# A change to a kernel

A Trainium2 kernel in raw Bass. Each change is traced through the code before it is run; then its result is given, and at the end why.

## The inputs

From the reference program:

~~~python
D_MODEL = 1024
BATCH = 1
SEQ = 512
DEPTH = 1
NORM_EPS = 1e-6
N_MOD = 6
RW_HEADS = 8
RW_HEAD_DIM = 64
RW_WIDTH = RW_HEADS * RW_HEAD_DIM
RW_DECAY_LORA = 64
RW_AAA_LORA = 64
RW_GATE_LORA = 128
RW_GN_EPS = 64e-5
RW_COLS = 3 * RW_WIDTH + RW_DECAY_LORA + RW_AAA_LORA + RW_GATE_LORA
NSA_HEADS = 8
NSA_KV_GROUPS = 2
NSA_HPG = NSA_HEADS // NSA_KV_GROUPS
NSA_HEAD_DIM = 64
NSA_WIDTH = NSA_HEADS * NSA_HEAD_DIM
NSA_KV_WIDTH = NSA_KV_GROUPS * NSA_HEAD_DIM
NSA_N_BRANCH = 3
NSA_COLS = NSA_WIDTH + 6 * NSA_KV_WIDTH + NSA_N_BRANCH * NSA_HEADS
CMP_LEN = 32
CMP_STRIDE = 16
CMP_RATIO = CMP_LEN // CMP_STRIDE
CMP_HIDDEN = 256
SEL_BLK = 64
SEL_RATIO = SEL_BLK // CMP_STRIDE
SEL_TOPN = 16
WINDOW = 512
Q_BLK = 128
ROPE_THETA = 10000.0
MASK_NEG = -1e30
SEL_FORCE = 1e9
N_BRANCHES = 2
MERGE_COLS = N_BRANCHES * D_MODEL
IN_COLS = RW_COLS + NSA_COLS + MERGE_COLS
N_EXPERT_GROUPS = 4
EXPERTS_PER_GROUP = 8
N_EXPERTS = N_EXPERT_GROUPS * EXPERTS_PER_GROUP
~~~

The reference program's inputs, by name, type and shape:

~~~text
x: float32 [1, 512, 1024]
c: float32 [1, 1024]
w_ada: float32 [1, 1024, 6144]
b_ada: float32 [1, 6144]
norm_mix_g: float32 [1, 1024]
w_in: float32 [1, 1024, 5144]
rwkv_mu: float32 [1, 1792]
rwkv_w0: float32 [1, 512]
rwkv_w2: float32 [1, 64, 512]
rwkv_a0: float32 [1, 512]
rwkv_a2: float32 [1, 64, 512]
rwkv_g2: float32 [1, 128, 512]
rwkv_kk: float32 [1, 512]
rwkv_ka: float32 [1, 512]
rwkv_rk: float32 [1, 8, 64]
rwkv_ln_w: float32 [1, 512]
rwkv_ln_b: float32 [1, 512]
cmp_pe_k: float32 [1, 32, 64]
cmp_w1_k: float32 [1, 2048, 256]
cmp_w2_k: float32 [1, 256, 64]
cmp_pe_v: float32 [1, 32, 64]
cmp_w1_v: float32 [1, 2048, 256]
cmp_w2_v: float32 [1, 256, 64]
p_rwkv: float32 [1, 512, 1024]
p_nsa: float32 [1, 512, 1024]
w_out: float32 [1, 1024, 1024]
norm_ffn_g: float32 [1, 1024]
w_router_grp: float32 [1, 1024, 4]
b_router_grp: float32 [1, 4]
w_router_exp: float32 [1, 1024, 32]
b_router_exp: float32 [1, 32]
moe_w_gate: float32 [1, 32, 1024, 512]
moe_w_up: float32 [1, 32, 1024, 512]
moe_w_down: float32 [1, 32, 512, 1024]
norm_final_g: float32 [1024]
~~~

## The kernel

This version passes the check below. Parts that the changes do not touch are left out, as marked.

~~~python
from contextlib import ExitStack
import numpy as np
import concourse.bass as bass
from concourse import mybir
P = 128
D = 1024
T = 512
NT = T // P
KD = D // P
RW = 512
HEADS = 8
HD = 64
# ... lines 13 to 21 left out
NG = 4
# ... lines 23 to 38 left out
def constants():
# ... lines 40 to 48 left out
        same = (i[:, None] % HD // (2 * m)) == (half_of[None, :] // (2 * m))
        parts[f"lvl{n}"] = same & (i[:, None] % (2 * m) < m) & (half_of[None, :] % (2 * m) >= m)
    parts["lvlid"] = i[:, None] % HD == half_of[None, :]
# ... lines 52 to 77 left out
    at, cols, n, common = {}, [], 0, 0
    for k in sorted(parts, key=late):
        at[k] = (n, n + parts[k].shape[1])
# ... lines 81 to 120 left out
def build(nc, A, out):
    consts_np, at, NC = constants()
    units = stream_units(A)
    index = {name: n for n, (name, _) in enumerate(units)}
# ... lines 125 to 127 left out
    for n, (_, parts) in enumerate(units):
# ... lines 129 to 134 left out
    with ExitStack() as top:
        stage_sems = []
        def sem(name):
            stage_sems.append(nc.alloc_semaphore(name))
            return stage_sems[-1]
# ... lines 140 to 148 left out
        more = []
# ... lines 150 to 153 left out
        ps = top.enter_context(nc.psum_tensor("ps", [P, 8, 512], F32))
# ... lines 155 to 162 left out
        s_const = sem("s_const")
# ... lines 164 to 189 left out
        def norm_mod(ctx, tag, src, u, uT, g_row, junk, shift, scale, keep_rows):
            s_sq, s_sc, s_rt, s_u, s_uT, s_ev, s_row = (sem(f"{tag}_{x}") for x in
# ... lines 192 to 229 left out
            def evacuate(eng, i):
                for b in range(2):
                    eng.wait_ge(s_uT, 2 * i + b + 1)
                    eng.activation(uT[:, 4 * b:4 * b + 4, P * i:P * i + P],
                                   ps[:, (2 * i + b) % 4, :].rearrange("p (k t) -> p k t", k=4),
                                   ACT.Copy).then_inc(s_ev, 1)
# ... lines 236 to 303 left out
        s_c, s_h, s_small = sem("s_c"), sem("s_h"), sem("s_small")
        s_csig, s_dve, s_bf, s_par, s_parT = sem("s_csig"), sem("s_dve"), sem("s_bf"), sem("s_par"), sem("s_parT")
        s_acc, s_modp, s_mod, s_zp, s_ze, s_zbz, s_shift = (sem(f"s_{x}") for x in
            "acc modp mod zp ze zbz shift".split())
        c_ld, c_pe, c_kc, c_blk, c_g1, c_th, c_h, c_kT, c_dve, c_v0 = (
            sem(f"c_{n}") for n in "ld pe kc blk g1 th h kT dve v0".split())
        s_gd = [sem(f"s_gd{n}") for n in range(2)]
        (w_ld, w_th, w_kk, w_sq, w_ss, w_lp, w_e, w_rk, w_use, w_b, w_A, w_rn, w_pool, w_job,
         w_jobA, w_jobD) = (
            sem(f"w_{n}") for n in "ld th kk sq ss lp e rk use b A rn pool job jobA jobD".split())
# ... lines 314 to 323 left out
        last_of = {u: n for n, (_, u, _, _) in enumerate(ztiles) if u}
# ... lines 325 to 335 left out
        job_at = {(kind, c): k for k, (_, kind, c) in enumerate(jobs)}
        by_act = [sum(kind in "HVWAU" for _, kind, _ in jobs[:k + 1]) for k in range(len(jobs))]
        by_dve = [sum(kind in "SBPKC" for _, kind, _ in jobs[:k + 1]) for k in range(len(jobs))]
        def jobs_after(n, kinds):
            return [(k, kind, c) for k, (at_, kind, c) in enumerate(jobs) if at_ == n and kind in kinds]
        def side(k):
            return ps[:, 6 + k % 2, :]
        scan_at, outs_at, exp_at = ({a: c for c, a in enumerate(t)} for t in
                                    ((18, 20, 22, 28), (19, 21, 23, 29), (18, 20, 22, 28)))
        with nc.Block() as block:
# ... lines 346 to 364 left out
            def _(pool):
# ... lines 366 to 381 left out
                for n, name in enumerate(("k", "v")):
# ... lines 383 to 404 left out
                for i in range(NT):
                    pool.wait_ge(s_ze, 21 + i)
                    for b in range(2):
# ... lines 408 to 411 left out
                        cos = C("cos")[:, 32 * i:32 * i + 32].unsqueeze(1).to_broadcast([P, 4, 32])
                        sin = C("sin")[:, 32 * i:32 * i + 32].unsqueeze(1).to_broadcast([P, 4, 32])
# ... lines 414 to 420 left out
                for n in range(2):
                    for half in range(2):
                        for g in range(2):
                            src = kc2[:, n, g, :].rearrange("p (m r x) -> p r m x", r=8, x=2)
                            link(pool.tensor_tensor(blk[n][:, 8 * half:8 * half + 8, g, :],
                                                    src[:, :, half:half + NCMP, 0],
                                                    peT[:, n, 8 * half:8 * half + 8].unsqueeze(2)
                                                    .to_broadcast([P, 8, NCMP]), ALU.add))
# ... lines 429 to 431 left out
            def _(act):
# ... lines 433 to 439 left out
                for u in range(4):
                    act.wait_ge(s_modp, u + 1)
                    act.activation(mod[:, u // 2, 512 * (u % 2):512 * (u % 2) + 512], ps[:, 4 + u % 2, :],
                                   ACT.Copy).then_inc(s_mod, 1)
                act.wait_ge(s_parT, 1)
                act.activation(par[:, :], ps[:, 6, 0:34], ACT.Copy).then_inc(s_mod, 1)
# ... lines 446 to 448 left out
                for n, (kind, _, i, _) in enumerate(ztiles):
# ... lines 450 to 471 left out
                    act.activation(dst, src, ACT.Sigmoid if kind == "zg" else ACT.Copy).then_inc(s_ze, 1)
# ... lines 473 to 492 left out
                    for k, kind, c in jobs_after(n, "HVWA"):
# ... lines 494 to 496 left out
                        elif kind == "V":
                            act.activation(vt[:, :, P * c:P * c + P], side(k).rearrange("p (i d) -> p i d", i=NT),
                                           ACT.Copy).then_inc(w_jobA, 1)
# ... lines 500 to 519 left out
                    for u in ada_later[n]:
                        act.wait_ge(s_modp, u + 1)
                        act.activation(mod[:, u // 2, 512 * (u % 2):512 * (u % 2) + 512], ps[:, 4 + u % 2, :],
                                       ACT.Copy).then_inc(s_mod, 1)
# ... lines 524 to 527 left out
            def _(dve):
# ... lines 529 to 556 left out
                def scan_and_key(c):
# ... lines 558 to 565 left out
                    link(dve.tensor_tensor(lp[:, :, 1:], cum, mid.to_broadcast([P, NT, P]), ALU.subtract))
# ... lines 567 to 569 left out
                    t0, t1 = zd[:, 0:T], tmp[:, c % 2, :]
# ... lines 571 to 574 left out
                    dve.scalar_tensor_tensor(t1, rT[:, c, :], par[:, 30 + c:31 + c], kT_[:, c, :], ALU.mult, ALU.mult)\
# ... lines 576 to 587 left out
                def compressed_hidden(k, c):
# ... lines 589 to 601 left out
                    else:
# ... lines 603 to 605 left out
                        for t in range(2):
                            dve.tensor_copy(hidv[:, t, :, :, 0:NCMP], h3v[:, t, :, :].unsqueeze(2)
                                            .to_broadcast([P, 2, 4, NCMP])).then_inc(c_h, 1)
# ... lines 609 to 617 left out
                for n in range(len(ztiles) + 1):
# ... lines 619 to 656 left out
                    if zg0 + 4 <= n < zg0 + 4 + NT:
# ... lines 658 to 663 left out
                        cos = C("cos")[:, 32 * m:32 * m + 32].unsqueeze(1).to_broadcast([P, 16, 32])
                        sin = C("sin")[:, 32 * m:32 * m + 32].unsqueeze(1).to_broadcast([P, 16, 32])
# ... lines 666 to 670 left out
            def _(pe):
                pe.wait_ge(s_const, 16)
                pe.wait_ge(s_c, 32)
                def spread_mod(u):
# ... lines 675 to 682 left out
                    pe.matmul(ps[:, 4 + u % 2, :], C("ident")[0:12, u:u + 1].to_broadcast([12, P]), bada[:, :],
# ... lines 684 to 744 left out
                for n, (kind, name, i, c0) in enumerate(ztiles):
# ... lines 746 to 799 left out
        (a_bf, a_qT, a_q, a_kT, a_k, a_sc, a_dve, a_cad, a_csub, a_cex, a_cp, a_cT, a_cTe, a_S, a_mx, a_ex, a_rc, a_scl, a_TR,
         a_evD, a_evA, a_PV, a_o, a_oe) = (
            sem(f"a_{n}") for n in ("bf qT q kT k sc dve cad csub cex cp cT cTe S mx ex rc scl TR "
                                    "evD evA PV o oe").split())
# ... lines 804 to 809 left out
        with nc.Block() as block:
# ... lines 811 to 825 left out
            def _(dve):
# ... lines 827 to 829 left out
                for g in range(2):
                    gt = gate[:, :, :].rearrange("p i (h b) -> p i h b", b=3)[:, :, 4 * g:4 * g + 4, 0]
                    link(dve.tensor_tensor(gseen[:, g, :, :], gt, C("cseen").unsqueeze(2).to_broadcast([P, NT, CT]), ALU.mult))
# ... lines 833 to 839 left out
                def compressed(step):
                    for g in range(2):
                        if step == 0:
                            dve.wait_ge(a_sc, 1)
                            mask = C("cmask").rearrange("p (i n) -> p i n", i=NT).unsqueeze(2).to_broadcast([P, NT, CT, 32])
# ... lines 845 to 849 left out
                        elif step == 2:
                            dve.tensor_tensor(rows(g), rows(g), cmx[:, g, :].unsqueeze(2).to_broadcast([P, NT * CT, 32]),
# ... lines 852 to 858 left out
                        elif step == 4:
                            dve.tensor_tensor(rows(g), rows(g), csum[:, g, :].unsqueeze(2).to_broadcast([P, NT * CT, 32]),
# ... lines 861 to 880 left out
            def _(act):
                for i in range(NT):
                    act.wait_ge(a_qT, i + 1)
                    act.activation(qT[:, :, P * i:P * i + P], ps[:, i, :].rearrange("p (j t) -> p j t", j=CT),
                                   ACT.Copy, scale=HD ** -0.5).then_inc(a_q, 1)
                for t in range(NI + LAG + 2):
# ... lines 887 to 900 left out
                    if 0 <= e < NI and e % 2 == 1:
# ... lines 902 to 904 left out
                        act.activation(probT[e % 2][:, :, 0:rows_of(e)], ps[:, 4:6, 0:rows_of(e)], ACT.Copy).then_inc(a_evA, 1)
                    if t == 7:
                        act.wait_ge(a_cT, 1)
                        act.activation(pcT[:, :, :], ps[:, 4:6, :], ACT.Copy).then_inc(a_cTe, 1)
                    o = (t - LAG - 1) // GI - 1
                    if o >= 0 and (t - LAG - 1) % GI == 0:
                        act.wait_ge(a_o, o + 1)
                        act.activation(ynT[:, o, :], ps[:, 6 + o % 2, :], ACT.Copy).then_inc(a_oe, 1)
# ... lines 913 to 982 left out
                        evicted(t - LAG - 1)
                        for g in range(2):
                            for i in range(NT):
                                ins = pe.transpose(ps[:, 4 + g, P * i:P * i + P], pcs[:, g, P * i:P * i + P], ident)
                        ins.then_inc(a_cT, 1)
                        pe.wait_ge(a_cTe, 1)
                    if 0 <= t - LAG < NI:
                        turned(t - LAG)
                    if 0 <= t - LAG - 1:
                        weighted(t - LAG - 1)
        stage2.close()
        attn.close()
        end_stage()
        stage3 = top.enter_context(ExitStack())
        def L8(name):
            a_, b_ = at[name]
            return late[:, a_ - NC:b_ - NC]
        lnw = alloc(stage3, "lnw", [P, RW])
        lnb = alloc(stage3, "lnb", [P, RW])
        g2 = alloc(stage3, "g2", [P, RW])
        zeros = alloc(stage3, "zeros", [P, D])
        yb = alloc(stage3, "yb", [P, RW])
        hm = alloc(stage3, "hm", [P, NT, HEADS])
        hv = alloc(stage3, "hv", [P, NT, HEADS])
        hs_ = alloc(stage3, "hs_", [P, NT, HEADS])
        yc, ysq = zeros[:, 0:RW], zeros[:, RW:D]
        q_ld, q_z, q_yc, q_sq, q_v, q_s, q_yb, q_done = (sem(f"q_{n}") for n in "ld z yc sq v s yb done".split())
        def yr(i):
            return zrT[:, 8:12, P * i:P * i + P]
        def by_head(ap):
            return ap.rearrange("p (h d) -> p h d", d=HD)
        def by_tile(ap):
            return ap.rearrange("p (c t) -> p c t", c=CT)
        def norm_step(dve, link, i, step):
            m_ = hm[:, i, :].rearrange("p (c b) -> p c b", b=2)
            y4 = y[:, i, :, :].rearrange("p c (b d) -> p c b d", b=2)
            if step == 0:
                if i == 0:
                    dve.wait_ge(q_z, 16)
                else:
                    dve.wait_ge(q_done, i)
                link(dve.tensor_reduce(m_, y4, AX, ALU.add))
                link(dve.tensor_scalar(m_, m_, 1.0 / HD, None, ALU.mult))
                dve.tensor_tensor(yc.rearrange("p (c b d) -> p c b d", b=2, d=HD), y4,
                                  m_.unsqueeze(3).to_broadcast([P, CT, 2, HD]), ALU.subtract).then_inc(q_yc, 1)
            elif step == 1:
                dve.wait_ge(q_sq, i + 1)
                link(dve.tensor_reduce(hv[:, i, :], by_head(ysq), AX, ALU.add))
                dve.tensor_scalar(hv[:, i, :], hv[:, i, :], 1.0 / HD, 64e-5, ALU.mult, ALU.add).then_inc(q_v, 1)
            elif step == 2:
                dve.wait_ge(q_s, i + 1)
                link(dve.reciprocal(hs_[:, i, :], hs_[:, i, :]))
                link(dve.tensor_tensor(by_head(yc), by_head(yc), hs_[:, i, :].unsqueeze(2).to_broadcast([P, HEADS, HD]),
                                       ALU.mult))
            elif step == 3:
                dve.wait_ge(q_ld, 48)
                link(dve.tensor_tensor(yc, yc, lnw[:, :], ALU.mult))
            else:
                dve.wait_ge(q_yb, i + 1)
                dve.tensor_tensor(yr(i), by_tile(yc), by_tile(yb[:, :]), ALU.add).then_inc(q_done, 1)
        def norm_square(act, i):
            act.wait_ge(q_yc, i + 1)
            act.activation(ysq, yc, ACT.Square).then_inc(q_sq, 1)
        def norm_root(act, i):
            act.wait_ge(q_v, i + 1)
            act.activation(hs_[:, i, :], hv[:, i, :], ACT.Sqrt).then_inc(q_s, 1)
        def norm_bonus(pool, link, i):
            pool.wait_ge(q_ld, 48)
            if i:
                pool.wait_ge(q_done, i)
            link(pool.tensor_tensor(by_head(yb[:, :]), by_head(vt[:, i, :]),
                                    bonus[:, i, :].unsqueeze(2).to_broadcast([P, HEADS, HD]), ALU.mult))
            pool.tensor_tensor(yb[:, :], yb[:, :], lnb[:, :], ALU.add).then_inc(q_yb, 1)
        chunk = top.enter_context(ExitStack())
        y = rT.rearrange("p c (i t) -> p i c t", i=NT)
        gb = [alloc(chunk, f"gb{q_}", [P, 2, 4, 2, P]) for q_ in range(2)]
        gk = [alloc(chunk, f"gk{q_}", [P, 2, 4, 2, P]) for q_ in range(2)]
        xf = [alloc(chunk, f"xf{q_}", [P, 2, 4, P]) for q_ in range(2)]
        ld, lm, xm, xt, t1 = ([alloc(chunk, f"{n}{q_}", [P, 2, 4, HD]) for q_ in range(2)]
                              for n in ("ld", "lm", "xm", "xt", "t1"))
# ... lines 1063 to 1070 stand in the diff
        NLV = 5
        halves = (slice(0, HD), slice(HD, P))
        def nth(k, q_, n):
            return 2 * NLV * k + 2 * (n - 1) + q_ + 1
        def b_load(c, m, p_):
            return 16 * (c // 2) + 4 * (c % 2) + 2 * m + p_
        def k_load(c, m, p_):
            return b_load(c, m, p_) + 8
        def b_bank(c, m, p_):
            if c < 2:
                return 4 * c + 2 * m + p_
            return (0, 1)[p_] if (c, m) == (3, 0) else (3, 7)[p_]
        def spread8(ap):
# ... lines 1084 to 1089 stand in the diff
                sp.dma_start(lnw[:, :], A["rwkv_ln_w"][0].partition_broadcast(P)).then_inc(q_ld, 16)
                sp.dma_start(lnb[:, :], A["rwkv_ln_b"][0].partition_broadcast(P)).then_inc(q_ld, 16)
                sp.dma_start(g2[:, :], A["rwkv_g2"][0]).then_inc(q_ld, 16)
                sp.wait_ge(q_ld, 48)
            @block.gpsimd
            def _(pool):
                link = Chain(pool, g_pool)
                link(pool.memset(zeros[:, :], 0.0))
                pool.dma_start(y_dram[NPAIR * P:, :].rearrange("(b p) d -> p b d", p=P),
                               zeros[:, :].unsqueeze(1).to_broadcast([P, OVER, D])).then_inc(q_z, 16)
                for q_ in range(2):
                    pool.memset(xf[q_][halves[1], :, :, 0:HD], 0.0).then_inc(g_xf0, 1)
                def level(k, q_, n):
                    if n == 1:
                        c = 2 * k + q_
# ... lines 1105 to 1114 stand in the diff
                        pool.wait_ge(g_t1, nth(k, q_, n - 1))
                    pool.tensor_tensor(lm[q_][:, :, :, :], ld[q_][:, :, :, :], spread8(L8(f"lvl{n}")), ALU.mult)\
                        .then_inc(g_lm, 1)
                for n in range(1, NLV + 1):
                    for q_ in range(2):
                        level(0, q_, n)
                for n in range(1, NLV + 1):
                    for q_ in range(2):
                        level(1, q_, n)
                    if n == 1:
                        norm_bonus(pool, link, 0)
                for i in range(1, NT - 1):
                    norm_bonus(pool, link, i)
            @block.vector
            def _(dve):
                link = Chain(dve, g_dve)
                a_ = at["incl"][0]
                mask = cst[:, a_:a_ + 2 * P].unsqueeze(1).to_broadcast([P, 2, 2 * P])
                def gram_out(dst, load, bank, m, p_):
                    dve.wait_ge(g_gr, load + 1)
                    dve.tensor_tensor(dst[:, p_, 2 * m:2 * m + 2, :, :].rearrange("p j a t -> p j (a t)"),
                                      ps[:, bank, :].rearrange("p (j n) -> p j n", j=2), mask, ALU.mult).then_inc(g_ge, 1)
                def b_out(c, m):
                    for p_ in range(2):
                        gram_out(gb[c % 2], b_load(c, m, p_), b_bank(c, m, p_), m, p_)
                def k_out(c, m):
                    for p_ in range(2):
                        gram_out(gk[c % 2], k_load(c, m, p_), 6 + p_, m, p_)
# ... lines 1143 to 1154 stand in the diff
                    norm_step(dve, link, i, step)
                def w_out(c):
                    dve.wait_ge(g_w, c + 1)
                    for p_ in range(2):
                        link(dve.tensor_copy(wsb.rearrange("p (j b) d -> p b j d", b=2)[:, p_, :, :],
                                             ps[:, 0 + p_, 0:256].rearrange("p (j d) -> p j d", j=4)))
                    dve.sem_inc(g_we, 1)
                def state_out(c):
                    dve.wait_ge(g_s, c + 1)
                    for p_ in range(2):
                        r0 = HD * p_
                        new = ps[r0:r0 + HD, 6, :].rearrange("p (c n) -> p c n", c=CT)[:, :, r0:r0 + HD]
                        st = state[r0:r0 + HD, :, :]
                        if c:
                            link(dve.tensor_tensor(st, st, new, ALU.add))
                            new = st
                        link(dve.tensor_tensor(st, new, carry[r0:r0 + HD, :, c:c + 1].to_broadcast([HD, CT, HD]),
                                               ALU.mult))
                    dve.sem_inc(g_se, 1)
                b_out(0, 0)
                b_out(0, 1)
                b_out(1, 0)
                first_xt(0)
                b_out(1, 1)
                first_xt(1)
                behind = {1: [(0, 0)], 2: [(0, 1)], 3: [(0, 2), (0, 3)], 4: [(0, 4), (1, 0)], 5: [(1, 1)]}
                for k in range(2):
                    for n in range(1, NLV + 1):
                        for q_ in range(2):
                            first_half(q_, k, n)
                        if n < NLV:
                            k_out(2 * k + (n - 1) // 2, (n - 1) % 2)
                        for i, step in behind[n] if k else ():
                            normed(i, step)
# ... lines 1189 to 1195 stand in the diff
                    if k:
                        normed(1, 3)
                        normed(1, 4)
                    state_out(2 * k)
                    w_out(2 * k + 1)
                    if k == 0:
                        dve.wait_ge(g_y, 1)
                        b_out(2, 0)
                        state_out(1)
                        b_out(2, 1)
                        dve.wait_ge(g_y, 2)
                        b_out(3, 0)
                        first_xt(2)
                        b_out(3, 1)
                        first_xt(3)
                for step in range(5):
                    normed(2, step)
            @block.scalar
# ... lines 1214 to 1240 stand in the diff
                        elif k and n in (2, 5):
                            norm_root(act, n // 4)
                    for q_ in range(2):
                        act.wait_ge(g_x2, 2 * k + q_ + 1)
                        act.activation(xf[q_][halves[0], :, :, HD:P], wide8(4 + q_)[halves[0], :, :, :], ACT.Copy)\
                            .then_inc(g_x2e, 1)
                    for c in (2 * k, 2 * k + 1):
                        for m in range(2):
                            act.wait_ge(g_kb, 2 * c + m + 1)
                            act.activation(kb[:, m, :], ps[:, 6 + m, :], ACT.Copy).then_inc(g_kbe, 1)
                        act.wait_ge(g_u, c + 1)
                        act.activation(usb, ps[:, 2, :].rearrange("p (h d) -> p h d", h=HEADS), ACT.Copy).then_inc(g_ue, 1)
                        if c == NT - 1:
                            norm_square(act, c - 1)
                        act.wait_ge(g_y, c + 1)
                        for p_ in range(2):
                            act.activation(y[:, c, :, HD * p_:HD * p_ + HD],
                                           ps[:, 4 + p_, 0:256].rearrange("p (j d) -> p j d", j=4), ACT.Copy)\
                                .then_inc(g_ye, 1)
                        if c == NT - 1:
                            norm_root(act, c - 1)
                        if c == 1:
                            lower(2)
                            lower(3)
            @block.tensor
            def _(pe):
                ident = C("ident")
                ar = zrT[:, :, :].rearrange("p t (c n) -> p t c n", c=NT)
                def gram(c, of, m, banks):
                    for j in range(2):
                        ct = 2 * m + j
                        for p_ in range(2):
                            r = halves[p_]
                            src = bt[r, ct, P * c:P * c + P] if of == "b" else zrT[r, 4 + ct, P * c:P * c + P]
                            ins = pe.matmul(ps[:, banks[p_], 256 * j:256 * j + 256], src, ar[r, ct:ct + 9:8, c, :],
                                            start=True, stop=True)
                            if j:
# ... lines 1278 to 1294 stand in the diff
                            if n == 1:
                                pe.wait_ge(g_x0e, 2 * k + q_ + 1)
# ... lines 1297 to 1303 stand in the diff
                            if k and n == 1:
                                pe.wait_ge(g_se, 2)
                            gram(c, "k", m, (6, 7))
                        for q_ in range(2):
                            pe.wait_ge(g_t1e, nth(k, q_, n))
                            if n > 1:
# ... lines 1310 to 1323 stand in the diff
                        pe.wait_ge(g_t2e, 2 * k + q_ + 1)
                        pe.wait_ge(g_xte, nth(k, q_, NLV))
                        for b_ in range(2):
                            for j in range(4):
                                o = HD * (4 * b_ + j)
                                ins = pe.matmul(ps[halves[0], 4 + q_, o:o + HD], t1[q_][halves[1], b_, j, :],
                                                xf[q_][halves[1], b_, j, HD:P], start=True, stop=True)
                        ins.then_inc(g_x2, 1)
                def by_state(c, rows, banks, first, last):
                    for h_ in range(HEADS):
                        ct, p_ = h_ // 2, h_ % 2
                        r = halves[p_]
                        ins = pe.matmul(ps[:, banks[p_], HD * ct:HD * ct + HD], zrT[r, rows + ct, P * c:P * c + P],
                                        state[r, ct, :], start=(first and ct == 0), stop=(last and ct == CT - 1))
                    return ins
                def by_gram(g_, a_, rhs, banks, first, last):
                    for h_ in range(HEADS):
                        ct, p_ = h_ // 2, h_ % 2
                        ins = pe.matmul(ps[:, banks[p_], HD * ct:HD * ct + HD], g_[:, p_, ct, a_, :], rhs(h_),
                                        start=(first and ct == 0), stop=(last and ct == CT - 1))
                    return ins
                def recur(c):
                    q_ = c % 2
                    value = lambda h_: vt[:, c, HD * h_:HD * h_ + HD]
                    pe.wait_ge(g_ge, 16 * (c // 2 + 1))
                    ins = by_gram(gk[q_], 1, value, (0, 1), True, c == 0)
                    if c:
                        pe.wait_ge(g_se, c)
                        ins = by_state(c, 8, (0, 1), False, True)
                    ins.then_inc(g_w, 1)
                    for m in range(2):
                        for ct in range(CT):
                            src = (zrT[:, 4 + ct, P * c:P * c + P], bt[:, ct, P * c:P * c + P])[m]
                            ins = pe.transpose(ps[:, 6 + m, P * ct:P * ct + P], src, ident)
                        ins.then_inc(g_kb, 1)
                    pe.wait_ge(g_we, c + 1)
                    pe.wait_ge(g_xf0, 2)
                    pe.wait_ge(g_x2e, 2 * (c // 2 + 1))
                    for h_ in range(HEADS):
                        ins = pe.matmul(ps[:, 2, HD * h_:HD * h_ + HD], xf[q_][:, h_ % 2, h_ // 2, :], wsb[:, h_, :],
                                        start=True, stop=True)
                    ins.then_inc(g_u, 1)
                    if c % 2:
                        pe.wait_ge(g_ye, 2 * c)
                    if c:
                        by_state(c, 0, (4, 5), True, False)
                    by_gram(gk[q_], 0, value, (4, 5), c == 0, False)
                    pe.wait_ge(g_kbe, 2 * (c + 1))
                    if c == 1:
                        b_gram(2, 0)
                    pe.wait_ge(g_ue, c + 1)
                    if c < NT - 1:
                        for ct in range(CT):
                            o = ps[:, 6, P * ct:P * ct + P]
                            pe.matmul(o, kb[:, 1, P * ct:P * ct + P], usb[:, 2 * ct:2 * ct + 2, :], start=True, stop=False)
                            ins = pe.matmul(o, kb[:, 0, P * ct:P * ct + P], vt[:, c, P * ct:P * ct + P], start=False,
                                            stop=True)
                        ins.then_inc(g_s, 1)
                    by_gram(gb[q_], 0, lambda h_: usb[:, h_, :], (4, 5), False, True).then_inc(g_y, 1)
                    if c == 1:
                        pe.wait_ge(g_ge, b_load(2, 1, 0))
                        b_gram(2, 1)
                        b_gram(3, 0)
                        pe.wait_ge(g_ge, b_load(3, 0, 0))
                        b_gram(3, 1)
                for m in range(2):
                    b_gram(0, m)
                for m in range(2):
                    b_gram(1, m)
                inverse(0)
                recur(0)
                recur(1)
                inverse(1)
                recur(2)
                recur(3)
                pe.wait_ge(g_ye, 2 * NT)
        chunk.close()
        q_g, q_fin, q_dve, q_pool = (sem(f"q_{n}") for n in "g fin dve pool".split())
        with nc.Block() as block:
            @block.gpsimd
# ... lines 1404 to 1453 left out
        (m_yT, m_yTe, m_p, m_mg, m_mT, m_mTe, m_o, m_h, m_dve, m_h0, m_g, m_wr, m_lg) = (
            sem(f"m_{n}") for n in "yT yTe p mg mT mTe o h dve h0 g wr lg".split())
        m_gt = [sem(f"m_gt{n}") for n in range(2)]
# ... lines 1457 to 1472 left out
        ge = rb("ge", [P, NT, NG])
# ... lines 1474 to 1480 left out
        rx, ex, sx, kx, mx_, bx, px, ox, qx = (rb(n, [P, 2, NT]) for n in "r e s k m b p o q".split())
# ... lines 1482 to 1488 left out
        r_a, r_b, r_e, r_oh, r_rk, r_dve, r_at, r_tab, r_sl, r_ov, r_row = (
            sem(f"r_{n}") for n in "a b e oh rk dve at tab sl ov row".split())
# ... lines 1491 to 1495 left out
        x_in = [sem(f"x_in{q_}") for q_ in range(2)]
        y_st = [sem(f"y_st{q_}") for q_ in range(2)]
        e_idx, e_xT, e_xe, e_g, e_sl, e_u, e_hd, e_hT, e_he, e_d, e_y, e_seen = (
            sem(f"e_{n}") for n in "idx xT xe g sl u hd hT he d y seen".split())
        v_ld, v_idx, v_x, v_xT, v_xe, v_g, v_sl, v_hd, v_hT, v_he, v_d, v_y, v_st, v_seen = (
            sem(f"v_{n}") for n in "ld idx x xT xe g sl hd hT he d y st seen".split())
# ... lines 1502 to 1552 left out
        f_in = [sem(f"f_in{n}") for n in range(2 * NT)]
        f_ld, f_eps, f_h, f_sq, f_rt, f_o, f_out, f_dve = (sem(f"f_{n}") for n in "ld eps h sq rt o out dve".split())
        out_t = out[0].rearrange("(i p) d -> i p d", p=P)
        with nc.Block() as block:
# ... lines 1557 to 1652 left out
            def _(act):
                for n in range(NT):
                    act.wait_ge(m_yT, n + 1)
                    act.activation(yrT[:, :, P * n:P * n + P], ps[:, n, :].rearrange("p (j t) -> p j t", j=4), ACT.Copy)\
                        .then_inc(m_yTe, 1)
                for n in range(8):
                    act.wait_ge(m_mT, n + 1)
                    act.activation(mgT[:, 4 * (n % 2):4 * (n % 2) + 4, P * (n // 2):P * (n // 2) + P],
                                   ps[:, (4 if n < 6 else 2) + n % 2, :].rearrange("p (k t) -> p k t", k=4), ACT.Copy)\
# ... lines 1662 to 1670 left out
                act.activation(ge[:, :, :], ge[:, :, :], ACT.Exp).then_inc(r_e, 1)
# ... lines 1672 to 1679 left out
                def finish(b, it=None):
# ... lines 1681 to 1683 left out
                    act.activation(hdT, ps[:, 6, :].rearrange("p (j t) -> p j t", j=4), ACT.Copy).then_inc(e_he, 1)
# ... lines 1685 to 1711 left out
            def _(dve):
# ... lines 1713 to 1743 left out
                def wide(ap, n):
                    return ap.unsqueeze(2).to_broadcast([P, NT, n])
                def over_tiles(ap, n):
                    return ap.unsqueeze(1).to_broadcast([P, NT, n])
                def over_both(ap):
                    return ap.unsqueeze(1).to_broadcast([P, 2, NT, E])
# ... lines 1750 to 1754 left out
                TT(ge[:, :, :], lgg, wide(gmax[:, :], NG), ALU.subtract).then_inc(r_a, 1)
# ... lines 1756 to 1805 left out
                link(TT(oh_blk[:, :, :], C("iota")[:, 0:NBLK].unsqueeze(1).to_broadcast([P, 2 * NT, NBLK]),
                        bq.unsqueeze(2).to_broadcast([P, 2 * NT, NBLK]), ALU.is_equal))
                TS(at_block[:, :, 0, :], oh_blk[:, :, :], C("place"), None, ALU.mult).then_inc(r_at, 1)
                TT(at_block[:, :, 1, :], oh_blk[:, :, :], C("tile_of").unsqueeze(2).to_broadcast([P, 2 * NT, NBLK]),
# ... lines 1810 to 1816 left out
                link(dve.tensor_reduce(gsum[:, :], ge[:, :, :], AX, ALU.add))
# ... lines 1818 to 1821 left out
                link(TT(in0[:, :, :], ovi[0:1, :].unsqueeze(1).to_broadcast([1, OVER, E]),
                        C("iota")[0:1, 0:OVER].unsqueeze(2).to_broadcast([1, OVER, E]), ALU.is_le))
# ... lines 1824 to 2089 left out
~~~

## The check

Each version is built for the chip and then run in the instruction-level simulator with its race detector on. The run must end, and the outputs must be finite and agree with the reference within bounds. A version can fail by a data race, a semaphore race, a deadlock, NaN or inf, wrong values, a read of memory that it has not written, or a refusal by the build. The simulator fills memory that was never written with NaN and refuses most reads of bytes that still belong to an earlier tile. The race detector takes semaphore waits and drains, with what follows from them, as order. Queue order serves between TensorE's matmuls and transposes, except in the row-tile case below; on another engine it does not order a compute instruction's write after an earlier compute instruction's read, whatever the distance. It also counts as data races, when nothing orders them, two engines on one PSUM bank and 32-partition quadrant, reads included; two matmuls from different row tiles of one tiling mode into one bank and quadrant; and two Pool instructions in which different Q7 cores both read or both write the same 16 partitions, the cores being counted from each operand's start partition. A wait on an engine's compute instruction covers its earlier compute instructions. Most reads of SBUF or PSUM bytes last written under another tensor's name are refused, padding included.

## Change 1, to the kernel above

~~~diff
--- before.py
+++ after.py
@@ -1063,8 +1063,8 @@
         kb = alloc(chunk, "kb", [P, 2, RW])
         state = alloc(chunk, "state", [P, CT, HD])
         wsb, usb = (alloc(chunk, n, [P, HEADS, HD])[:, :, :] for n in ("wsb", "usb"))
-        g_gr, g_ge, g_ldA, g_ldP, g_xf0, g_xt0, g_x0, g_x0e, g_lm, g_t1, g_t1e, g_x, g_xe, g_xt, g_xte = (
-            sem(f"g_{n}") for n in "gr ge ldA ldP xf0 xt0 x0 x0e lm t1 t1e x xe xt xte".split())
+        g_gr, g_ge, g_ldA, g_xf0, g_xt0, g_x0, g_x0e, g_lm, g_t1, g_t1e, g_x, g_xe, g_xt, g_xte = (
+            sem(f"g_{n}") for n in "gr ge ldA xf0 xt0 x0 x0e lm t1 t1e x xe xt xte".split())
         g_t2, g_t2e, g_x2, g_x2e = (sem(f"g_{n}") for n in "t2 t2e x2 x2e".split())
         g_kb, g_kbe, g_w, g_we, g_u, g_ue, g_y, g_ye, g_s, g_se, g_dve, g_pool = (
             sem(f"g_{n}") for n in "kb kbe w we u ue y ye s se dve pool".split())
@@ -1084,6 +1084,12 @@
             return ap.unsqueeze(1).unsqueeze(1).to_broadcast([ap.shape[0], 2, 4, HD])
         def wide8(bank):
             return ps[:, bank, :].rearrange("p (b j t) -> p b j t", b=2, j=4)
+        def two(q_):
+            return ps[:, 2 * q_:2 * q_ + 2, 0:4 * HD].rearrange("p o (m t) -> p o m t", m=4)
+        def as_two(ap):
+            return ap.rearrange("p b (j o) t -> p o (b j) t", o=2)
+        def id_two():
+            return L8("lvlid").unsqueeze(1).unsqueeze(1).to_broadcast([P, 2, 4, HD])
         with nc.Block() as block:
             @block.sync
             def _(sp):
@@ -1105,10 +1111,8 @@
                         pool.wait_ge(g_ge, b_load(c, 1, 1) + 1)
                         if q_ or k:
                             pool.wait_ge(g_lm, nth(k, q_, n) - 1)
-                        r = halves[1]
-                        pool.tensor_copy(ld[q_][r, :, :, :], gb[q_][r, :, :, 1, HD:P]).then_inc(g_ldP, 1)
-                        pool.wait_ge(g_ldP, c + 1)
-                        pool.wait_ge(g_ldA, c + 1)
+                        for b, r in enumerate(halves):
+                            link(pool.tensor_copy(ld[q_][r, :, :, :], gb[q_][r, :, :, 1, HD * b:HD * b + HD]))
                         if k:
                             pool.wait_ge(g_t1, nth(0, q_, NLV))
                     else:
@@ -1143,12 +1147,11 @@
                 def first_xt(c):
                     t = xt[c % 2][:, :, :, :]
                     dve.wait_ge(g_ldA, c + 1)
-                    dve.wait_ge(g_ldP, c + 1)
-                    link(dve.tensor_tensor(t, ld[c % 2][:, :, :, :], spread8(L8("lvl0")), ALU.mult))
+                    link(dve.tensor_tensor(t, t, spread8(L8("lvl0")), ALU.mult))
                     dve.tensor_tensor(t, t, spread8(L8("lvlid")), ALU.add).then_inc(g_xt0, 1)
                 def first_half(q_, k, n):
                     dve.wait_ge(g_t1, nth(k, q_, n))
-                    dve.tensor_tensor(t1[q_][:, :, :, :], wide8(q_), spread8(L8("lvlid")), ALU.add).then_inc(g_t1e, 1)
+                    dve.tensor_tensor(as_two(t1[q_][:, :, :, :]), two(q_), id_two(), ALU.add).then_inc(g_t1e, 1)
                 def normed(i, step):
                     if step == 0:
                         dve.wait_ge(g_ye, 2 * (i + 1))
@@ -1189,7 +1192,7 @@
                     for q_ in range(2):
                         dve.wait_ge(g_t2, 2 * k + q_ + 1)
                         r = halves[1]
-                        dve.tensor_copy(t1[q_][r, :, :, :], wide8(q_)[r, :, :, :]).then_inc(g_t2e, 1)
+                        dve.tensor_copy(t1[q_][r, :, :, :], wide8(2 * q_)[r, :, :, :]).then_inc(g_t2e, 1)
                     if k:
                         normed(1, 2)
                     w_out(2 * k)
@@ -1214,27 +1217,29 @@
             def _(act):
                 def lower(c):
                     act.wait_ge(g_ge, b_load(c, 1, 1) + 1)
-                    if c >= 2:
-                        act.wait_ge(g_lm, nth(0, c % 2, NLV))
-                    r = halves[0]
-                    act.activation(ld[c % 2][r, :, :, :], gb[c % 2][r, :, :, 1, 0:HD], ACT.Copy).then_inc(g_ldA, 1)
+                    for odd in range(2):
+                        for b in range(2):
+                            ins = act.activation(xt[c % 2][halves[b ^ odd], :, odd::2, :],
+                                                 gb[c % 2][halves[b], :, odd::2, 1, HD * b:HD * b + HD], ACT.Copy)
+                    ins.then_inc(g_ldA, 1)
                 lower(0)
                 lower(1)
                 for k in range(2):
                     for q_ in range(2):
                         act.wait_ge(g_x0, 2 * k + q_ + 1)
-                        act.activation(xm[q_][:, :, :, :], wide8(2 + q_), ACT.Copy).then_inc(g_x0e, 1)
+                        act.activation(as_two(xm[q_][:, :, :, :]), two(q_), ACT.Copy).then_inc(g_x0e, 1)
                     for n in range(1, NLV + 1):
                         for q_ in range(2):
                             act.wait_ge(g_x, nth(k, q_, n))
-                            act.activation(xm[q_][:, :, :, :], wide8(2 + q_), ACT.Copy).then_inc(g_xe, 1)
+                            act.activation(as_two(xm[q_][:, :, :, :]), two(q_), ACT.Copy).then_inc(g_xe, 1)
                             act.wait_ge(g_xt, nth(k, q_, n))
                             if n < NLV:
                                 act.activation(xt[q_][:, :, :, :], wide8(4 + q_), ACT.Copy).then_inc(g_xte, 1)
                             else:
-                                for b in range(2):
-                                    ins = act.activation(xf[q_][halves[b], :, :, HD * b:HD * b + HD],
-                                                         wide8(4 + q_)[halves[b], :, :, :], ACT.Copy)
+                                for odd in range(2):
+                                    for b in range(2):
+                                        ins = act.activation(xf[q_][halves[b], :, odd::2, HD * b:HD * b + HD],
+                                                             wide8(4 + q_)[halves[b ^ odd], :, odd::2, :], ACT.Copy)
                                 ins.then_inc(g_xte, 1)
                         if k and n in (1, 4):
                             norm_square(act, n // 4)
@@ -1278,17 +1283,22 @@
                                 ins.then_inc(g_gr, 1)
                 def b_gram(c, m):
                     gram(c, "b", m, [b_bank(c, m, p_) for p_ in range(2)])
-                def blocks(bank, lhs, rhs):
+                def blocks(banks, lhs, rhs, swapped_in, swapped_out):
                     for b_ in range(2):
                         for j in range(4):
-                            for r in halves:
-                                ins = pe.matmul(ps[r, bank, HD * (4 * b_ + j):HD * (4 * b_ + j) + HD], lhs[r, b_, j, :],
+                            for b in range(2):
+                                r = halves[b ^ (j % 2 if swapped_in else 0)]
+                                o = halves[b ^ (j % 2 if swapped_out else 0)]
+                                at_ = HD * (4 * b_ + j) if len(banks) == 1 else HD * (2 * b_ + j // 2)
+                                ins = pe.matmul(ps[o, banks[j % len(banks)], at_:at_ + HD], lhs[r, b_, j, :],
                                                 rhs(r, b_, j), start=True, stop=True)
                     return ins
                 def inverse(k):
                     for q_ in range(2):
                         pe.wait_ge(g_xt0, 2 * k + q_ + 1)
-                        blocks(2 + q_, xt[q_], lambda r, b_, j: L8("lvlid")[r, :]).then_inc(g_x0, 1)
+                        if k and q_ == 0:
+                            pe.wait_ge(g_ge, b_load(3, 0, 1) + 1)
+                        blocks((2 * q_, 2 * q_ + 1), xt[q_], lambda r, b_, j: L8("lvlid")[r, :], True, False).then_inc(g_x0, 1)
                     for n in range(1, NLV + 1):
                         for q_ in range(2):
                             pe.wait_ge(g_lm, nth(k, q_, n))
@@ -1297,7 +1307,7 @@
                                 pe.wait_ge(g_ge, b_load(2 * k + 1, 0, 1) + 1)
                             else:
                                 pe.wait_ge(g_xe, nth(k, q_, n - 1))
-                            blocks(q_, lm[q_], lambda r, b_, j: xm[q_][r, b_, j, :]).then_inc(g_t1, 1)
+                            blocks((2 * q_, 2 * q_ + 1), lm[q_], lambda r, b_, j: xm[q_][r, b_, j, :], False, True).then_inc(g_t1, 1)
                         if n < NLV:
                             c, m = 2 * k + (n - 1) // 2, (n - 1) % 2
                             pe.wait_ge(g_ge, k_load(c, m, 0))
@@ -1310,14 +1320,14 @@
                                 pe.wait_ge(g_xte, nth(k, q_, n - 1))
                             elif k:
                                 pe.wait_ge(g_ye, 4)
-                            blocks(2 + q_, xt[q_], lambda r, b_, j: t1[q_][r, b_, j, :]).then_inc(g_x, 1)
-                            blocks(4 + q_, t1[q_], lambda r, b_, j: xt[q_][r, b_, j, :]).then_inc(g_xt, 1)
+                            blocks((2 * q_, 2 * q_ + 1), xt[q_], lambda r, b_, j: t1[q_][r, b_, j, :], True, False).then_inc(g_x, 1)
+                            blocks((4 + q_,), t1[q_], lambda r, b_, j: xt[q_][r, b_, j, :], True, True).then_inc(g_xt, 1)
                     for q_ in range(2):
                         pe.wait_ge(g_xe, nth(k, q_, NLV))
                         for b_ in range(2):
                             for j in range(4):
                                 o = HD * (4 * b_ + j)
-                                ins = pe.matmul(ps[halves[1], q_, o:o + HD], gb[q_][halves[0], b_, j, 1, HD:P],
+                                ins = pe.matmul(ps[halves[1], 2 * q_, o:o + HD], gb[q_][halves[0], b_, j, 1, HD:P],
                                                 xm[q_][halves[0], b_, j, :], start=True, stop=True)
                         ins.then_inc(g_t2, 1)
                     for q_ in range(2):
~~~

### Trace

1. Inventory of the diff, in order.
- Semaphore `g_ldP` is removed.
- `two`, `as_two` and `id_two` are new views: PSUM banks 2q_ and 2q_+1 (columns 0..255), a split of j by parity, and the identity.
- Pool `level` at n == 1 now copies both halves of `ld`, each through `link`. The waits on `g_ldP` and `g_ldA` go.
- `first_xt` works in place on `xt` and loses its `g_ldP` wait. `first_half` reads banks 2q_ and 2q_+1.
- The DVE copy of t2 reads bank 2q_.
- ACT `lower` writes `xt` in four pieces and loses its `g_lm` wait. `xm` comes from two banks, and `xf` from four pieces.
- `blocks` takes a bank tuple and two swap flags. `inverse` uses them, gains a `g_ge` wait, and moves t2 to bank 2q_.

2. Leftover uses of `g_ldP`: its old increment, the wait in `level` and the wait in `first_xt` are all removed. No printed line names it afterwards.

3. Does the view match the writes? `blocks` with two banks uses `banks[j % 2]` and `at_ = HD * (2 * b_ + j // 2)`. For b_=1, j=3 with q_=0 that is bank 1, columns 192..255. In `two(0)` this is o=1, m=3. `as_two` puts o=1, (b j')=(1,1) at b=1, j=3. The merge has b stride 256 and j' stride 128 × 2 = 256, so it is uniform. The last write ends at column 256, which is the limit of `two`. The index maps agree.

4. Operand shapes: `as_two(t1)` has three free dims, steps 64, 128 and 1. The passing `mask` of shape [P, NT, CT, 32] with a broadcast middle dim also has three, in the same kind of vector op. One input is PSUM and the other SBUF. One read spans two banks, as `ps[:, 4:6, :]` does elsewhere. The PSUM write dtype rule is untouched.

5. Data placement. `lower` writes `xt[halves[b ^ odd], :, odd::2]` from diagonal block b, so for odd j the halves are exchanged. The four (odd, b) pairs cover both halves and all j, so no `xt` byte is unwritten. Do the masks hold when exchanged? The level mask uses `i[:, None] % HD // (2 * m)` and `i % (2 * m)`, and `lvlid` uses `i % HD`; all repeat every 64 partitions. The exchange changes no mask value.

6. Algebra by hand, j=1, b=0.
- x0, flags (True, False): rows `halves[1]` of `xt` hold block 0, and the output goes to `halves[0]`, so `xm` is unswapped.
- t1, flags (False, True): `lm` and `xm` rows `halves[0]`, output `halves[1]`, so `t1` is swapped.
- x, flags (True, False): swapped `xt` with swapped `t1`, output `halves[0]`.
- xt, flags (True, True): rows `halves[1]`, output `halves[1]`, columns `HD * (4 * b_ + j)`. This fits `wide8(4 + q_)`, copied straight to `xt`.
- At n=5, `xf[halves[b]]` reads `wide8[halves[b ^ odd]]` and undoes the swap.
For j even every flag has no effect. In each matmul lhs and rhs share the same rows. Products match the old ones.

7. t2 and x2: t2 uses `gb` and unswapped `xm` on `halves[0]`, and writes `ps[halves[1], 2 * q_, o:o + HD]` over the full 512 columns. DVE reads `wide8(2 * q_)[r]` into `t1[halves[1]]`. x2 then uses `xf[halves[1]]` columns HD:P, block 1. Consistent.

8. Row tiles in one bank and quadrant. Bank 2q_ (even j) gets row 0 to output 0 and row 1 to output 1. Bank 2q_+1 (odd j) gets row 1 to output 0 and row 0 to output 1, for x0, t1 and x alike. Bank 4+q_ always has row = output. Thus one row tile per bank quadrant inside and across these calls. t2 sends row 0 to output 1 in bank 2q_, against row 1 from x. Is that ordered? `pe.wait_ge(g_xe, nth(k, q_, NLV))` follows ACT's read of x, and closes it.

9. Reuse of banks 0..3 within a level. t1 at n=1 waits `g_x0e`, later ones wait `g_xe` of n-1. x waits `g_t1e`. ACT reads after `g_x`, DVE after `g_t1`. PE, DVE and ACT therefore alternate on each pair, and q_=0 and q_=1 use disjoint pairs. The Trainium skill's PSUM page makes even read against read on a bank and quadrant a collision between engines; DVE's t1 read and ACT's x read are separated by `g_t1e` then `g_x`.

10. Entry to inverse(0): x0 for q_=0 writes banks 0 and 1, formerly unused there until t1. c=0 grams occupy banks 0..3. `g_xt0` ≥ 1 follows `g_ldA` ≥ 1, which follows `g_ge` ≥ b_load(0,1,1)+1 = 4. All four reads are over. Banks 4 and 5 are guarded by `g_ge` ≥ 6 before t1 at n=1; banks 6 and 7 by k_load(0,0,0) = 8.

11. Entry to inverse(1): b_gram(3,0) used banks 0 and 1. The new wait is b_load(3,0,1)+1 = 22. Counts: 16 after k=0, 18 and 20 after c=2, 22 after `b_out(3, 0)`. DVE issues `b_out(3, 0)` before `first_xt(2)`, which needs only `g_ldA` ≥ 3 and so `g_ge` ≥ 20; no cycle. Bank 3 was read by `b_out(3, 1)` before `first_xt(3)`, and x0 for q_=1 waits `g_xt0` ≥ 4. Bank 2's `usb` read is behind PE's `g_ue` wait. Banks 0 and 1 from w of c=1 are behind `g_we`.

12. Exit to recur: `by_gram` writes banks 0 and 1. Bank 0 was read by DVE (`g_t2e` waited for both q_), bank 1 by ACT (`g_xe` waited before t2). Bank 2 takes the u product after `g_t2e` ≥ 2k+2. Bank 3 takes b_gram(2,0) after ACT's x read, awaited before t2 for q_=1. Nothing is left unread.

13. The dropped ACT waits. `lower(2)` overwrites `xt[0]`, last read by PE at n=5. ACT itself waited `g_xt` nth(0,0,5)=9, and for `xt[1]` 10, before writing `xf`. `ld` no longer has an ACT writer or a DVE reader, so the removed `g_lm` wait protected nothing remaining. For the gb reads `lower` waits `g_ge` 20 and 24.

14. Pool: can the second `ld` copy or the product race across Q7 cores? The copy on `halves[1]` uses cores 0..3 for partitions 64..127, while the product uses cores 4..7 there. The skill's GPSIMD page says program order does not separate cores. `Chain` is left out, but `link(...)` guards same-engine read-after-writes elsewhere in the print, including `norm_bonus` on Pool, so it supplies the wait. Previous products are covered by `g_lm` ≥ 1, 10 and 11 for (k,q_) = (0,1), (1,0), (1,1). The `lm` overwrite still waits `g_t1`.

15. `gb` overwrite by `b_out(2, 0)`: it follows `g_y` ≥ 1, behind PE's `g_lm` waits, which follow both Pool copies. ACT's `gb` reads end before `g_ldA`, waited by DVE. `ins.then_inc(g_ldA, 1)` on the fourth piece covers the first three.

16. Weighing: no fault was found. The riskiest new access is x0 for q_=0 of inverse(1) into banks 0 and 1; `pe.wait_ge(g_ge, b_load(3, 0, 1) + 1)` together with `g_xt0` closes it. Next is the Pool copy pair, resting on `link`. The forecast is that the version passes.

Verdict before the run: it passes the check (chance of passing: 88 in 100).

### Result

The version passed the check. It also gave the right result on a Trainium2 chip.

## Why change 1 passed

A near version failed with a data race:

~~~text
PsumBankConflict: PSUM bank conflict (core 0): PE WRITE(ps) and the earlier PE WRITE(ps) both use PSUM bank 2, partitions 0-31, and nothing orders them: the earlier instruction is PE instruction #1072 and engine PE is only synchronized with PE instructions through #1067. PSUM collision: two Tensor Engine matmuls from different row tiles (stationary operands at SBUF partitions 0 and 64, tiling mode 64x64) write the same PSUM bank quadrant (partitions 0-63 and 0-63) without ordering. The PE array runs different row tiles of one tiling mode concurrently; on trn2 this is NRT error 1004 (PSUM_COLLISION) at 4 or more fp32 columns per matmul and silently wrong sums at 1-2 columns.
[cut]
~~~

From that version to this one:

~~~diff
--- before.py
+++ after.py
@@ -1085,4 +1085,10 @@
         def wide8(bank):
             return ps[:, bank, :].rearrange("p (b j t) -> p b j t", b=2, j=4)
+        def two(q_):
+            return ps[:, 2 * q_:2 * q_ + 2, 0:4 * HD].rearrange("p o (m t) -> p o m t", m=4)
+        def as_two(ap):
+            return ap.rearrange("p b (j o) t -> p o (b j) t", o=2)
+        def id_two():
+            return L8("lvlid").unsqueeze(1).unsqueeze(1).to_broadcast([P, 2, 4, HD])
         with nc.Block() as block:
             @block.sync
@@ -1146,5 +1152,5 @@
                 def first_half(q_, k, n):
                     dve.wait_ge(g_t1, nth(k, q_, n))
-                    dve.tensor_tensor(t1[q_][:, :, :, :], wide8(q_), spread8(L8("lvlid")), ALU.add).then_inc(g_t1e, 1)
+                    dve.tensor_tensor(as_two(t1[q_][:, :, :, :]), two(q_), id_two(), ALU.add).then_inc(g_t1e, 1)
                 def normed(i, step):
                     if step == 0:
@@ -1187,5 +1193,5 @@
                         dve.wait_ge(g_t2, 2 * k + q_ + 1)
                         r = halves[1]
-                        dve.tensor_copy(t1[q_][r, :, :, :], wide8(q_)[r, :, :, :]).then_inc(g_t2e, 1)
+                        dve.tensor_copy(t1[q_][r, :, :, :], wide8(2 * q_)[r, :, :, :]).then_inc(g_t2e, 1)
                     if k:
                         normed(1, 2)
@@ -1222,16 +1228,17 @@
                     for q_ in range(2):
                         act.wait_ge(g_x0, 2 * k + q_ + 1)
-                        act.activation(xm[q_][:, :, :, :], wide8(2 + q_), ACT.Copy).then_inc(g_x0e, 1)
+                        act.activation(as_two(xm[q_][:, :, :, :]), two(q_), ACT.Copy).then_inc(g_x0e, 1)
                     for n in range(1, NLV + 1):
                         for q_ in range(2):
                             act.wait_ge(g_x, nth(k, q_, n))
-                            act.activation(xm[q_][:, :, :, :], wide8(2 + q_), ACT.Copy).then_inc(g_xe, 1)
+                            act.activation(as_two(xm[q_][:, :, :, :]), two(q_), ACT.Copy).then_inc(g_xe, 1)
                             act.wait_ge(g_xt, nth(k, q_, n))
                             if n < NLV:
                                 act.activation(xt[q_][:, :, :, :], wide8(4 + q_), ACT.Copy).then_inc(g_xte, 1)
                             else:
-                                for b in range(2):
-                                    ins = act.activation(xf[q_][halves[b], :, :, HD * b:HD * b + HD],
-                                                         wide8(4 + q_)[halves[b], :, :, :], ACT.Copy)
+                                for odd in range(2):
+                                    for b in range(2):
+                                        ins = act.activation(xf[q_][halves[b], :, odd::2, HD * b:HD * b + HD],
+                                                             wide8(4 + q_)[halves[b ^ odd], :, odd::2, :], ACT.Copy)
                                 ins.then_inc(g_xte, 1)
                         if k and n in (1, 4):
@@ -1277,5 +1284,5 @@
                 def b_gram(c, m):
                     gram(c, "b", m, [b_bank(c, m, p_) for p_ in range(2)])
-                def blocks(bank, lhs, rhs, swapped_in, swapped_out):
+                def blocks(banks, lhs, rhs, swapped_in, swapped_out):
                     for b_ in range(2):
                         for j in range(4):
@@ -1283,5 +1290,6 @@
                                 r = halves[b ^ (j % 2 if swapped_in else 0)]
                                 o = halves[b ^ (j % 2 if swapped_out else 0)]
-                                ins = pe.matmul(ps[o, bank, HD * (4 * b_ + j):HD * (4 * b_ + j) + HD], lhs[r, b_, j, :],
+                                at_ = HD * (4 * b_ + j) if len(banks) == 1 else HD * (2 * b_ + j // 2)
+                                ins = pe.matmul(ps[o, banks[j % len(banks)], at_:at_ + HD], lhs[r, b_, j, :],
                                                 rhs(r, b_, j), start=True, stop=True)
                     return ins
@@ -1289,5 +1297,7 @@
                     for q_ in range(2):
                         pe.wait_ge(g_xt0, 2 * k + q_ + 1)
-                        blocks(2 + q_, xt[q_], lambda r, b_, j: L8("lvlid")[r, :], True, False).then_inc(g_x0, 1)
+                        if k and q_ == 0:
+                            pe.wait_ge(g_ge, b_load(3, 0, 1) + 1)
+                        blocks((2 * q_, 2 * q_ + 1), xt[q_], lambda r, b_, j: L8("lvlid")[r, :], True, False).then_inc(g_x0, 1)
                     for n in range(1, NLV + 1):
                         for q_ in range(2):
@@ -1298,5 +1308,5 @@
                             else:
                                 pe.wait_ge(g_xe, nth(k, q_, n - 1))
-                            blocks(q_, lm[q_], lambda r, b_, j: xm[q_][r, b_, j, :], False, True).then_inc(g_t1, 1)
+                            blocks((2 * q_, 2 * q_ + 1), lm[q_], lambda r, b_, j: xm[q_][r, b_, j, :], False, True).then_inc(g_t1, 1)
                         if n < NLV:
                             c, m = 2 * k + (n - 1) // 2, (n - 1) % 2
@@ -1311,6 +1321,6 @@
                             elif k:
                                 pe.wait_ge(g_ye, 4)
-                            blocks(2 + q_, xt[q_], lambda r, b_, j: t1[q_][r, b_, j, :], True, False).then_inc(g_x, 1)
-                            blocks(4 + q_, t1[q_], lambda r, b_, j: xt[q_][r, b_, j, :], True, n < NLV).then_inc(g_xt, 1)
+                            blocks((2 * q_, 2 * q_ + 1), xt[q_], lambda r, b_, j: t1[q_][r, b_, j, :], True, False).then_inc(g_x, 1)
+                            blocks((4 + q_,), t1[q_], lambda r, b_, j: xt[q_][r, b_, j, :], True, True).then_inc(g_xt, 1)
                     for q_ in range(2):
                         pe.wait_ge(g_xe, nth(k, q_, NLV))
@@ -1318,5 +1328,5 @@
                             for j in range(4):
                                 o = HD * (4 * b_ + j)
-                                ins = pe.matmul(ps[halves[1], q_, o:o + HD], gb[q_][halves[0], b_, j, 1, HD:P],
+                                ins = pe.matmul(ps[halves[1], 2 * q_, o:o + HD], gb[q_][halves[0], b_, j, 1, HD:P],
                                                 xm[q_][halves[0], b_, j, :], start=True, stop=True)
                         ins.then_inc(g_t2, 1)
~~~

The easiest place to break is the parity swap inside `blocks`. With `swapped_in` true and `swapped_out` false, even j goes from stationary rows 0 to output partitions 0-63, and odd j from rows 64 to the same output partitions.

The near version put both into `2 + q_`. Its message names bank 2, stationary partitions 0 and 64, and nothing ordering the writes. The likely pair is j=0 and j=1 of `x0` at q_=0; the message prints no loop indices. The rule is in the message and the PSUM page: different row tiles of one tiling mode may not write one bank and quadrant at the same time, and queue order does not help.

Here `banks[j % len(banks)]` sends even j to bank 2q_ and odd j to 2q_+1, so each output quadrant of a bank has one row tile for x0, t1 and x alike. `two` and `as_two` read that layout back.

The near version's last `xt` call used `n < NLV`, false at n=5, which would mix row tiles in bank 4+q_ too (not run that far). Now it is `True, True`, and the `xf` copies undo the swap. The later t2 and x2 products do change row tile in a bank, but wait on `g_xe` and `g_xte` first.

The trace in hindsight. The forecast was right. Step 8 decided it, giving the row tile per bank and quadrant for each call. One statement there is false: "Bank 4+q_ always has row = output". The x2 product writes `ps[halves[0], 4 + q_, ...]` from `t1[q_][halves[1], ...]`, row tile 64 into output 0; `pe.wait_ge(g_xte, nth(k, q_, NLV))` orders it after the xt product.

Step 16 closed its riskiest access with the `g_ge` ≥ 22 wait together with `g_xt0`. The `g_ge` wait adds no order: `g_xt0` ≥ 3 already follows `b_out(3, 0)` on DVE.

Step 14 rested on the left-out `Chain`; the pass supports its reading. The pass also settles the three-dim and two-bank operands of step 4.

To carry over. When a swap of partition halves lets matmuls of one group reach the same output half from different row tiles of one tiling mode, tabulate row tile, bank and output quadrant for every call and for the next writer of that bank, and require one row tile or a wait (as here, through the reader) or an explicit drain.
